# A change to a kernel

A Trainium2 kernel in raw Bass. Each change is traced through the code before it is run; then its result is given, and at the end why.

## The inputs

From the reference program:

~~~python
D_MODEL = 1024
BATCH = 1
SEQ = 256
DEPTH = 2
CHUNK = 64
N_META = 16
N_PAD = CHUNK - N_META
N_MIXERS = 2
RMS_EPS = 1e-6
L2_EPS = 1e-6
GDN_QK_HEADS = 8
GDN_V_HEADS = 16
GDN_HEAD_DIM = 128
GDN_CONV = 4
GDN_KEY_DIM = GDN_QK_HEADS * GDN_HEAD_DIM
GDN_VAL_DIM = GDN_V_HEADS * GDN_HEAD_DIM
GDN_QKV_DIM = 2 * GDN_KEY_DIM + GDN_VAL_DIM
GDN_IN = GDN_QKV_DIM + GDN_VAL_DIM + 2 * GDN_V_HEADS
ML_HEADS = 4
ML_QK_DIM = 128
ML_V_DIM = 256
ML_GATE_CAP = 15.0
ML_QK_TOT = ML_HEADS * ML_QK_DIM
ML_V_TOT = ML_HEADS * ML_V_DIM
ML_IN = 2 * ML_QK_TOT + 2 * ML_V_TOT + 2 * ML_HEADS
FFN_DIM = 2816
FFN_CONV = 3
N_GDN_LAYERS = (DEPTH + 1) // 2
N_ML_LAYERS = DEPTH // 2
DEPTH_2 = 1
MEM_LEN = 256
CHUNK_2 = 128
SG_GROUPS = 8
SG_GROUP_DIM = 64
SG_WIDTH = SG_GROUPS * SG_GROUP_DIM
MLA_HEADS = 8
MLA_NOPE = 64
MLA_ROPE = 32
MLA_V = 64
MLA_QK = MLA_NOPE + MLA_ROPE
MLA_Q_RANK = 384
MLA_KV_RANK = 256
MLA_WIDTH = MLA_HEADS * MLA_V
MEM_HEADS = 4
MEM_HEAD_DIM = 128
N_BRANCH = 3
def setup_inputs(seed=0):
    out = dict(first_inputs(seed))
    for name, value in second_inputs(seed + 1).items():
        if name != "x":
            out[name + "_2"] = value
    return out
def setup_inputs(seed=0):
    import zlib
    import numpy as np
    out = dict(_drawn_inputs(seed))
    spreads = {}
    factors = {'ffn_conv_b': 4.093,
     'ffn1_norm_2': 5.904,
     'mix_norm_2': 5.487,
     'b_gate_2': 8.0,
     'sg_ln_g_2': 22.352,
     'sg_ln_b_2': 47.763,
     'sg_b_2': 3.609,
     'mla_cq_norm_2': 8.0,
     'mla_ckv_norm_2': 8.0,
     'mla_q_norm_2': 8.0,
     'mla_k_norm_2': 8.0,
     'mem_norm_2': 8.0,
     'mem_q_norm_2': 8.0,
     'mem_k_norm_2': 8.0,
     'ffn2_norm_2': 6.057}
    for name, (base, spread) in spreads.items():
        noise = np.random.default_rng([zlib.crc32(name.encode()), seed]).standard_normal(out[name].shape)
        drawn = base * np.exp(spread * noise) if base else spread * noise
        out[name] = __import__('jax').numpy.asarray(drawn.astype(out[name].dtype))
    for name, factor in factors.items():
        out[name] = (out[name] * factor).astype(out[name].dtype)
    return out
~~~

## The kernel

This version passes the check below. Parts that the changes do not touch are left out, as marked.

~~~python
from contextlib import ExitStack
import numpy as np
import concourse.bass as bass
from concourse import mybir
F32 = mybir.dt.float32
F32R = mybir.dt.float32r
I32 = mybir.dt.int32
ALU = mybir.AluOpType
ACT = mybir.ActivationFunctionType
AX_X = mybir.AxisListType.X
P = 128
D = 1024
DB = D // P
SEQ = 256
META = 16
T = META + SEQ
TILES = [(0, META), (META, P), (META + P, P)]
HQ, HV = 8, 16
FF = 2816
FB = FF // P
ML_H = 4
MLA_H, NOPE, ROPE, QK = 8, 64, 32, 96
MEM_H = 4
# ... lines 24 to 29 left out
SLOTS = 4
SLOT = 2048
SPLIT_SLOTS = 2
WORK = 23100
BANKS = 4
PHASES = [
    ("gdn_ba", 1, 1, 1, 8, False), ("gdn_qkv", 16, 2, 1, 16, True), ("gdn_z", 8, 2, 1, 16, True), ("gdn_out", 8, 1, 1, 16, True),
# ... lines 37 to 46 stand in the diff
class Phase:
    def __init__(self, name, slabs, parts, per_product, blocks, split):
        self.name, self.slabs, self.parts, self.per_product, self.blocks, self.split = name, slabs, parts, per_product, blocks, split
        self.products = slabs * parts // per_product
        self.turn = SLOTS * per_product if parts < BANKS and per_product > 1 else SLOTS
# ... lines 52 to 54 left out
        ph = Phase(*args)
        ph.slab0, ph.product0, ph.part0, ph.word0 = slab, product, part, word
# ... lines 57 to 60 left out
        ph.end = product
        out[ph.name] = ph
    return out, slab, word
PLAN, SLABS, STREAM_WORDS = plan()
# ... lines 65 to 68 left out
    ph = SLAB_OF[n]
# ... lines 70 to 72 left out
    at = 0
# ... lines 74 to 91 left out
    def sem(self, name):
        if name not in self.sems:
            self.sems[name] = self.make_sem(name)
        return self.sems[name]
    def begin(self, name):
        self.pos[name] = 0
    def inc(self, ins, name, step=None):
        self.pos[name] = self.pos.get(name, 0) + 1
        if step is not None:
            key = (name, step)
            assert self.seen.get(key, self.pos[name]) == self.pos[name], key
            self.seen[key] = self.pos[name]
        self.seen[name] = max(self.seen.get(name, 0), self.pos[name])
        return ins.then_inc(self.sem(name), 1)
    def value(self, name, step, turn=0):
        per = self.counts.get(name, 1)
        at = per if step == "last" else self.counts.get((name, step), 1)
# ... lines 109 to 111 left out
    def at(self, name, step="last", turn=0):
        return self.sem(name), self.value(name, step, turn)
    def own(self, eng, name, turn=0):
# ... lines 115 to 117 left out
def program(nc, x_t, meta_t, mem_t, positions, stream, consts, params, sg_w_t, sg_bias, out_t, counts):
    with ExitStack() as ctx:
# ... lines 120 to 124 left out
        S = Steps(make_sem, counts)
        def sb(name, shape, dt=F32):
            return ctx.enter_context(nc.sbuf_tensor(name, shape, dt))
        ring = sb("ring", [P, SLOTS, SLOT])
# ... lines 129 to 134 left out
        hs = sb("hs", [P, DB, T])
        a = sb("a", [P, DB, T])
        mix = sb("mix", [P, DB, T])
        sq = sb("sq", [P, DB, T])
        rs = sb("rs", [P, 2, T])
# ... lines 140 to 142 left out
        ps = [ctx.enter_context(nc.psum_tensor(f"bank{i}", [P, 512], F32))[:, :] for i in range(8)]
        def cn(name, lo=0, n=None):
            at, size = CONST_COLS[name]
            return Cn[:, at + lo:at + lo + (size if n is None else n)]
# ... lines 147 to 149 left out
        def area(at, *shape, of=None):
            n = int(np.prod(shape))
            v = (work if of is None else of)[:, at:at + n]
            if len(shape) == 2:
                v = v.rearrange("p (a b) -> p a b", b=shape[1])
            if len(shape) == 3:
                v = v.rearrange("p (a b c) -> p a b c", b=shape[1], c=shape[2])
            return v
        ident, ones = cn("ident"), cn("ones")
        weights_in = [S.sem(f"weights_in{i}") for i in range(SLOTS)]
# ... lines 160 to 166 stand in the diff
                self.u = j if per_turn == 0 else i * per_turn + j
                self.at = j * size
                self.more = 0 if per_turn == 0 else i * (per_turn * size * ph.per_product)
                self.more4 = 0 if per_turn == 0 else i * (per_turn * size // BANKS)
            def ready(self, eng, m=0):
                eng.wait_ge(product_done, self.more + (self.ph.part0 + (self.at + m + 1) * self.ph.per_product))
            def bank(self, m=0):
                return ps[(self.ph.product0 + self.at + m) % BANKS]
            def free(self, ins, m=0):
                return ins.then_inc(bank_free[(self.ph.product0 + self.at + m) % BANKS], 1)
            def was_read(self, eng, m=0, before=0):
                b = self.ph.product0 + self.at + m - before
                eng.wait_ge(bank_free[b % BANKS], self.more4 + (b // BANKS + 2))
        hi_done, lo_done = S.sem("hi_done"), S.sem("lo_done")
        prepared = {"hi": 0, "lo": 0}
        def split_slab(eng, which, s, ph=None, i=None):
# ... lines 183 to 199 left out
        def each_product(eng, name, size, body, table=None, turns=None, split=None, late=None, lag=0):
# ... lines 201 to 247 left out
        def stream_pe(pe, name, x, n):
            ph = PLAN[name]
            kb = ph.blocks // ph.parts
            def slab(j, i, looped):
                nslab = ph.slab0 + j
                if ph.split:
                    done = SPLIT_AT[nslab] + 1
                    slot = (done - 1) % SPLIT_SLOTS
                    pe.wait_ge(lo_done, i * ph.turn + done if looped else done)
                else:
                    arrived = 16 * (nslab // SLOTS + 1)
                    pe.wait_ge(weights_in[nslab % SLOTS], i * (4 * ph.turn) + arrived if looped else arrived)
                for m in range(ph.parts):
                    part = j * ph.parts + m
                    b = ph.product0 + part // ph.per_product
                    free = b // BANKS + 1
                    begins, ends = part % ph.per_product == 0, part % ph.per_product == ph.per_product - 1
                    if begins:
                        pe.wait_ge(bank_free[b % BANKS], i * (ph.turn * ph.parts // ph.per_product // BANKS) + free if looped else free)
                    out = ps[b % BANKS][:, 0:n]
                    for k in range(kb):
                        at = (m * kb + k) * P
                        first, last = begins and k == 0, ends and k == kb - 1
                        kx = part % ph.per_product * kb + k
                        if ph.split:
                            hi, lo = x(m, kx)
                            pe.matmul(out, w_hi[:, slot, at:at + P], hi, start=first, stop=False)
                            pe.matmul(out, w_hi[:, slot, at:at + P], lo, start=False, stop=False)
                            mm = pe.matmul(out, w_lo[:, slot, at:at + P], hi, start=False, stop=last)
                        else:
                            mm = pe.matmul(out, ring[:, nslab % SLOTS, at:at + P], x(m, kx), start=first, stop=last)
                    mm.then_inc(product_done, 1)
            turns, done = ph.slabs // ph.turn, 0
            if turns >= 2:
                with pe.Fori(0, turns) as i:
                    for j in range(ph.turn):
                        slab(j, i, True)
                done = turns * ph.turn
            for j in range(done, ph.slabs):
                slab(j, 0, False)
        A_HI, A_LO = (area(at, DB, T, of=work_r) for at in (WORK - 2 * DB * T, WORK - DB * T))
        STEPS = 8
        def split_act(act, use, src, hi, blocks, n, ready=None):
            S.begin("x_hi")
            per = blocks // STEPS
            for i in range(STEPS):
                if ready is not None:
                    ready(per * i + per - 1)
                k = slice(per * i, per * i + per)
                S.inc(act.activation(hi[:, k, 0:n], src[:, k, 0:n], ACT.Copy), "x_hi", i)
        def split_dve(dve, use, src, hi, lo, blocks, n):
            S.begin("x_lo")
            per = blocks // STEPS
            for i in range(STEPS):
                k = slice(per * i, per * i + per)
                dve.wait_ge(*S.at("x_hi", i, use))
                S.inc(dve.tensor_tensor(lo[:, k, 0:n], src[:, k, 0:n], hi[:, k, 0:n].bitcast(F32), ALU.subtract), "x_lo", i)
        def split_input(pe, hi, lo, n, arrive=None):
# ... lines 306 to 309 left out
                    arrive(k)
                return hi[:, k, 0:n], lo[:, k, 0:n]
# ... lines 312 to 318 stand in the diff
            S.inc(act.activation(sq[:, k, 0:n], src, ACT.Square), f"{kind}_act", f"sq{k}")
        def norm_act(act, use, src, blocks, n, width, ready=None, kind="norm"):
            if src is not None:
                for k in range(blocks):
                    if ready is not None:
                        ready(k)
# ... lines 325 to 336 stand in the diff
            dve.wait_ge(*S.at(f"{kind}_act", "rms", use))
            S.inc(dve.reciprocal(rs[:, 0, 0:n], rs[:, 1, 0:n]), f"{kind}_dve", "rstd")
            dve.wait_ge(*S.at(f"{kind}_dve", "rstd", use))
            if add is not None:
                S.begin("norm_add")
            for k in range(blocks + 1):
                if k < blocks:
                    S.inc(dve.scalar_tensor_tensor(out=dst(k), in0=src(k), scalar=gain(k), in1=rs[:, 0, 0:n],
                                                   op0=ALU.mult, op1=ALU.mult), f"{kind}_dve", f"k{k}")
                if add is not None and k >= 1:
                    dve.wait_ge(*S.at(f"{kind}_dve", f"k{k - 1}", use))
                    S.inc(dve.tensor_tensor(add[1](k - 1), add[1](k - 1), dst(k - 1), ALU.add), "norm_add", k - 1)
        rrow = sb("rrow", [HV, 2, T])
        def rown_act(act, use, squares, n, rows, scale, eps):
            S.begin("rown_act")
            for src, dst in squares:
# ... lines 353 to 359 stand in the diff
            S.inc(dve.reciprocal(rrow[0:rows, 0, 0:n], rrow[0:rows, 1, 0:n]), "rown_dve", "rows")
        def rown_pe(pe, use, sqr, blocks, per_row, n, rows):
            S.begin("rown_pe")
            if use == 3:
                pe.wait_ge(*S.at("mla_act", "ksq"))
            else:
                pe.wait_ge(S.sem("rown_squares"), (1, 2, 3, 3, 5)[use])
# ... lines 367 to 373 stand in the diff
        raw_c = area(8704, 4, T + 3)
        conv_y = area(8704 + 4 * (T + 3), 4, T)
        rows_at = 8704 + 8 * T + 12
        R_BETA, R_G, R_EG, R_EGL, R_NBEG, R_X, R_Y, R_A, R_Z = range(9)
        row = [work[0:HV, rows_at + i * T:rows_at + (i + 1) * T] for i in range(9)]
# ... lines 379 to 381 left out
        bc = area(8704, 16, T)
# ... lines 383 to 398 left out
        bc0 = area(2048, 64, META, of=spare)
# ... lines 400 to 427 left out
        scratch = nc.dram_tensor("rows_scratch", (64, T), F32, kind="Internal").ap()
# ... lines 429 to 433 left out
        def on_all(ap_tensor, offset, *dims):
            return bass.AP(ap_tensor.tensor, offset, [[0, P], *[list(d) for d in dims]])
        PSA, PSB, PSC, PSD = ps[4], ps[5], ps[6], ps[7]
# ... lines 437 to 482 left out
        def cols_dve(dve):
            dve.wait_ge(*S.at("rows_pe"))
            for c, (t0, n) in enumerate(TILES):
                src = PSB[0:n, c * 64:c * 64 + 64].rearrange("p (a b) -> p a b", b=HV)
                S.inc(dve.tensor_copy(colv[0:n, c, :, :], src[:, 0:3, :]), "cols_dve")
                S.inc(dve.tensor_copy(colb[0:n, c, :], src[:, 3, :]), "cols_dve")
        CONV_AHEAD = 4
        at, n = PARAM_COLS["gdn_conv"]
        gdn_taps = Pm[:, at:at + n].rearrange("p (b t) -> p b t", t=4)
        def qkv_act(act):
# ... lines 493 to 515 left out
        def bank(c, i):
            return ps[4 * (c % 2) + i]
# ... lines 518 to 523 left out
        def down(v, n):
            return v.unsqueeze(2).broadcast_to([v.shape[0], v.shape[1], n])
# ... lines 526 to 537 stand in the diff
                else:
                    pool.wait_ge(*S.at("first_pe", f"Y{l - 1}"))
                inc(pool.tensor_tensor(c0["Am"], c0["A0T"], over(lvl[0:META, l, 0:META], HV), ALU.mult), f"Am{l}")
# ... lines 541 to 547 stand in the diff
            own()
            inc(dve.tensor_tensor(c0["dec"], c0["dec"], down(colv[0:META, 0, 1, :], META), ALU.subtract), "diff")
# ... lines 550 to 575 left out
                inc(dve.tensor_copy(St0[:, 4 * b:4 * b + 4, :], tile4(ps[b])), "S" if b else None)
# ... lines 577 to 592 left out
                inc(act.activation(St0[:, 4 * b:4 * b + 4, :], tile4(ps[b]), ACT.Copy), "S" if b == 3 else None)
        def first_pe(pe):
# ... lines 595 to 631 left out
            for h in range(HV):
                mm = pe.matmul(ps[6][:, h * META:(h + 1) * META], vb0[0:META, h, :], c0["attn"][:, h, :], start=True, stop=True)
            inc(mm, "o")
# ... lines 635 to 648 stand in the diff
        def ahead_diff(dve, t):
# ... lines 650 to 671 left out
        def group_pool(pool, g, last):
# ... lines 673 to 681 left out
            for l in range(2, L1):
                for c in CHUNKS:
                    pool.wait_ge(*S.at("scan_pe", f"Y{c}.{l - 1}", g))
                    on_level(c, l)
# ... lines 686 to 692 stand in the diff
            inc = lambda ins, step=None: S.inc(ins, "scan_dve", step)
# ... lines 694 to 697 left out
            half = lambda v, i: tile4(v)[:, 2 * i:2 * i + 2, :]
# ... lines 699 to 739 left out
            inc(dve.tensor_tensor(St2, St2, tile4(bank(1, 3)), ALU.add), "S")
# ... lines 741 to 1096 left out
        def ml_norm_pool(pool):
            pool.wait_ge(*S.at("rown_dve", "rows", 2))
            pool.dma_start(scr_h, rrow[0:ML_H, 0, :]).then_inc(S.sem("ml_norm_out"), 16)
            pool.wait_ge(S.sem("ml_norm_out"), 16)
            pool.dma_start(mbc, on_all(scr_h, 0, (T, ML_H), (1, T))).then_inc(S.sem("ml_norm_in"), 16)
        def ml_gate_dve(dve):
            S.inc(dve.tensor_tensor(mlT[:, 16:24, :], hT, mlT[:, 16:24, :], ALU.mult), "mlg_dve")
        def ml_norm_dve(dve):
            dve.wait_ge(S.sem("ml_norm_in"), 16)
            S.own(dve, "mlg_dve")
            for k in range(8):
# ... lines 1108 to 1151 stand in the diff
                un.was_read(act, 1, before=8)
                un.free(act.activation(sg2[un.j % 4], un.bank()[:, 0:SEQ], ACT.Silu))
            each_product(act, name, 2, body, ACT.Silu, split="hi")
        def up_dve(dve, name):
            def body(un):
                un.ready(dve, 1)
                un.was_read(dve, 0)
                dve.wait_ge(*S.at("hid_pool", turn=un.u + (FB if name == "up3" else 0)))
                un.free(dve.tensor_tensor(h2_new[:, un.j % 4, :], un.bank(1)[:, 0:SEQ], sg2[un.j % 4], ALU.mult), 1)
            each_product(dve, name, 2, body, split="lo")
        def up_pool2(pool, name):
            def body(un):
                turn = un.u + (FB if name == "up3" else 0) + 4
# ... lines 1165 to 1184 left out
        def phase_read(eng, name, upto=None):
            ph = PLAN[name]
            total = ph.products if upto is None else upto
            for j in range(max(0, total - 4), total):
                Unit(ph, 1, j, 0, 0).was_read(eng)
# ... lines 1190 to 1193 left out
        qmT = area(u_at + 3072, MEM_H, SEQ)
        ckvT = area(u_at + 4096, 2, SEQ)
        gat = area(u_at + 4608, 24, SEQ)
        br_at = u_at + 4608 + 6144
# ... lines 1198 to 1202 left out
        def in_act(act):
            for name, fn, dst in (("in_uv", ACT.Gelu, lambda j: (uT if j < 4 else vT)[:, j % 4, :]),
                                  ("in_cq_kr", ACT.Copy, lambda j: cqT[:, j, :]),
                                  ("in_qm", ACT.Copy, lambda j: qmT[:, j, :]),
# ... lines 1207 to 1212 stand in the diff
        Wsg = area(0, 8, P)
        sg_tok = area(1024, 2, 512)
# ... lines 1215 to 1290 left out
        sq_k = sq2[:, 0:2048].rearrange("p (a b) -> p a b", b=SEQ)
# ... lines 1292 to 1326 left out
        def mla_in_pe(pe):
# ... lines 1328 to 1331 left out
            pe.wait_ge(weights_in[slot], 16 * (MV.slab0 // SLOTS + 1))
            for m in range(2):
                b = MV.product0 + m
                pe.wait_ge(bank_free[b % BANKS], b // BANKS + 1)
                for k in range(2):
                    mm = pe.matmul(ps[b % BANKS][:, :], ckvn[:, k, m * P:(m + 1) * P], ring[:, slot, k * 512:(k + 1) * 512],
# ... lines 1338 to 1343 stand in the diff
                    pe.wait_ge(*S.at("rown_act", "root", 3))
                if i >= 2:
                    pe.wait_ge(*S.at("mla_dve", f"rope{i - 2}"))
# ... lines 1347 to 1371 left out
        def mla_rope_dve(dve):
# ... lines 1373 to 1377 left out
            for i in range(8):
# ... lines 1379 to 1382 left out
                inc(dve.tensor_tensor(x, x, both(trig[0:QK, 3, :]), ALU.mult))
# ... lines 1384 to 1389 stand in the diff
            pool.wait_ge(*S.at("rown_dve", "rows", 3))
            pool.dma_start(scr_q, rrow[:, 0, 0:SEQ]).then_inc(S.sem("mla_rows_out"), 16)
# ... lines 1392 to 1399 stand in the diff
                for x, gain, off in ((qmT, "mq_norm", 0), (kmem, "mk_norm", 4)):
                    S.inc(dve.scalar_tensor_tensor(out=x[:, h, :], in0=x[:, h, :], scalar=pm(gain), in1=sq_q[:, off + h, :],
                                                   op0=ALU.mult, op1=ALU.mult), "memq_dve")
# ... lines 1403 to 1408 stand in the diff
        def attention(eng, engine, kind):
            causal = kind == "mla"
            H = MLA_H if causal else MEM_H
            scale = (QK if causal else P) ** -0.5
            rows = QK if causal else P
            inc = lambda ins, step=None: S.inc(ins, f"{kind}att_{engine}", step)
            wait = lambda other, step: eng.wait_ge(*S.at(f"{kind}att_{other}", step))
# ... lines 1416 to 1424 left out
            if engine == "pe":
                def scores(h):
                    if h >= 2:
                        wait(*(("dve", f"read{h - 2}") if causal else ("act", f"e{h - 2}")))
# ... lines 1429 to 1431 left out
                scores(0)
# ... lines 1433 to 1438 stand in the diff
                    for i in range(2):
# ... lines 1440 to 1479 left out
            if engine == "act":
# ... lines 1481 to 1490 left out
                for h in range(H + 1):
                    if h < H:
                        st = soft[:, h % 2]
                        wait("dve", f"n{h}")
                        for i, (lo, hi) in enumerate(part):
                            src = prob[h % 2] if causal else ps[4 + h % 2]
                            inc(eng.activation(prob[h % 2][:, lo:hi], src[:, lo:hi], ACT.Exp, bias=st[:, 1, i:i + 1], scale=scale,
# ... lines 1498 to 1503 stand in the diff
            def body(un):
# ... lines 1505 to 1522 left out
        H1 = lambda k: hs[:, k, :]
        A1 = lambda k: a[:, k, :]
        M1 = lambda k: mix[:, k, :]
        H2 = lambda k: h2[:, k, :]
        A2 = lambda k: a[:, k, 0:SEQ]
        gain = lambda name, base=0: (lambda k: pm(name, base + k))
# ... lines 1529 to 1534 stand in the diff
            for n, ph in enumerate(SLAB_OF):
                size = ph.blocks * P
                if n - SLOTS in SPLIT_AT:
                    sp.wait_ge(lo_done, SPLIT_AT[n - SLOTS] + 1)
                elif n >= SLOTS:
                    sp.wait_ge(product_done, done_value(n - SLOTS))
                sp.dma_start(ring[:, n % SLOTS, 0:size],
                             stream[word:word + P * size].rearrange("(p c) -> p c", p=P)).then_inc(weights_in[n % SLOTS], 16)
                word += P * size
            phase_read(sp, "down3")
            sp.dma_start(out_t.rearrange("(k p) t -> p k t", p=P), h2).then_inc(S.sem("out_stored"), 16)
# ... lines 1546 to 1553 stand in the diff
            ml_pool(pool)
# ... lines 1555 to 1562 left out
            memq_pool(pool)
# ... lines 1564 to 1573 stand in the diff
            qkv_act(act)
            act.wait_ge(*S.at("qkv_act", turn=31 + CONV_AHEAD))
# ... lines 1576 to 1584 left out
            for layer in range(2):
                if layer:
# ... lines 1587 to 1593 left out
                    split_act(act, 5, hT, ML_HI, 8, T, ready=lambda k: act.wait_ge(*S.at("mln_dve", k)))
                    evac_mix_act(act, "ml_out", 5)
                norm_act(act, 1 + 4 * layer, None, 8, T, D)
                norm_act(act, 2 + 4 * layer, H1, 8, T, D, ready=lambda k: act.wait_ge(*S.at("norm_add", k, 2 * layer)))
                act.wait_ge(*S.at("ffn_zero", turn=layer))
                split_act(act, 3 + 3 * layer, a, A_HI, 8, T, ready=normed(act, 2 + 4 * layer))
# ... lines 1600 to 1614 stand in the diff
            norm_act(act, 0, lambda k: ckvT[:, k, :], 2, SEQ, 256, kind="ckv")
# ... lines 1616 to 1628 stand in the diff
        def _(dve):
            for i in range(BANKS):
                dve.memset(rs[:, 0, 4 * i:4 * i + 4], 0.0).then_inc(bank_free[i], 1)
            dve.memset(raw_c[:, :, 0:3], 0.0).then_inc(S.sem("qkv_dve"), CONV_AHEAD * 3)
            dve.memset(rs[:, 0, 16:20], 0.0).then_inc(S.sem("qkv_act"), CONV_AHEAD)
            dve.memset(rs[:, 0, 20:24], 0.0).then_inc(S.sem("up_dve"), 2 * 4)
            dve.memset(rs[:, 0, 32:36], 0.0).then_inc(S.sem("gate_dve"), 4 * 2)
            dve.memset(rs[:, 0, 36:40], 0.0).then_inc(S.sem("hid_pool"), 4 * 2)
            dve.memset(rs[:, 0, 24:28], 0.0).then_inc(S.sem("up_act"), 2)
            dve.memset(rs[:, 0, 28:32], 0.0).then_inc(S.sem("up_pool"), 2 * 3)
            for i in range(BANKS):
                dve.wait_ge(bank_free[i], 1)
            dve.wait_ge(S.sem("up_pool"), 6)
            dve.wait_ge(S.sem("qkv_act"), CONV_AHEAD)
# ... lines 1643 to 1645 left out
            dve.wait_ge(S.sem("up_dve"), 8)
# ... lines 1647 to 1653 stand in the diff
            rows_dve(dve)
# ... lines 1655 to 1665 left out
            for layer in range(2):
# ... lines 1667 to 1685 left out
                conv_up_dve(dve, layer)
# ... lines 1687 to 1703 stand in the diff
            norm_dve(dve, 0, SEQ, lambda k: cqT[:, k, :], gain("cq_norm"), lambda k: cqn[:, k, :], 3, kind="cq")
# ... lines 1705 to 1707 left out
            mla_in_dve(dve)
# ... lines 1709 to 1721 stand in the diff
        @block.tensor
# ... lines 1723 to 1728 stand in the diff
            stream_pe(pe, "gdn_qkv", a_parts(0, T), T)
# ... lines 1730 to 1736 left out
            for layer in range(2):
# ... lines 1738 to 1748 left out
                norm_pe(pe, 2 + 4 * layer, 8, T)
# ... lines 1750 to 1763 stand in the diff
            norm_pe(pe, 0, 3, SEQ, kind="cq")
# ... lines 1765 to 1767 left out
            pe.wait_ge(*S.at("mla_dve", "heads"))
# ... lines 1769 to 1775 stand in the diff
            pe.wait_ge(*S.at("mematt_act", "o3"))
# ... lines 1777 to 1783 stand in the diff
def stream_layout(w):
    parts = []
    def cat(columns_, kb, per_slab):
        blocks = np.stack([c.reshape(kb, P, P) for c in columns_])
        m = blocks.shape[0]
        blocks = blocks.reshape(m // per_slab, per_slab * kb, P, P).transpose(0, 2, 1, 3)
        parts.append(np.ascontiguousarray(blocks).reshape(-1))
    def split(x):
        return [x[:, i:i + P] for i in range(0, x.shape[1], P)]
    def pad(x, places):
        out = np.zeros((x.shape[0], P), x.dtype)
        for at, src in places:
# ... lines 1796 to 1799 left out
        cat([b for pair in zip(g, u) for b in pair], DB, 2)
# ... lines 1801 to 1810 left out
    cat([pad(mi, [(0, mi[:, o4:o4 + ML_H]), (32, mi[:, o4 + ML_H:])])], DB, 1)
# ... lines 1812 to 1820 stand in the diff
    cat(split(wi[:, 1024:1408]) + [pad(wi, [(NOPE, wi[:, 1664:1696])])], DB, 2)
# ... lines 1822 to 1826 left out
    kpart = np.stack([pad(ukv, [(0, ukv[:, P * h:P * h + NOPE])]).reshape(2, P, P) for h in range(MLA_H)])
# ... lines 1828 to 1833 stand in the diff
    ffn(w["ffn2_w_gu_2"][0], w["ffn2_w_down_2"][0])
# ... lines 1835 to 1837 left out
def const_layout():
# ... lines 1839 to 1841 left out
        at, n = CONST_COLS[name]
# ... lines 1843 to 1856 left out
    half = ROPE // 2
# ... lines 1858 to 1862 left out
    row_of = np.zeros((P, 31))
# ... lines 1864 to 1877 left out
        at, n = PARAM_COLS[name]
# ... lines 1879 to 1892 left out
    for name, src in (("ffn1_norm", "ffn1_norm_2"), ("mix_norm", "mix_norm_2"), ("ffn2_norm", "ffn2_norm_2"), ("mem_norm", "mem_norm_2"),
                      ("b_gate", "b_gate_2"), ("sg_g", "sg_ln_g_2"), ("sg_b", "sg_ln_b_2"), ("cq_norm", "mla_cq_norm_2"),
                      ("ckv_norm", "mla_ckv_norm_2"), ("mq_norm", "mem_q_norm_2"), ("mk_norm", "mem_k_norm_2")):
# ... lines 1896 to 1924 left out
~~~

## The check

Each version is built for the chip and then run in the instruction-level simulator with its race detector on. The run must end, and the outputs must be finite and agree with the reference within bounds. A version can fail by a data race, a semaphore race, a deadlock, NaN or inf, wrong values, a read of memory that it has not written, or a refusal by the build. The simulator fills memory that was never written with NaN and refuses most reads of bytes that still belong to an earlier tile. The race detector takes semaphore waits and drains, with what follows from them, as order. Queue order serves between TensorE's matmuls and transposes, except in the row-tile case below; on another engine it does not order a compute instruction's write after an earlier compute instruction's read, whatever the distance. It also counts as data races, when nothing orders them, two engines on one PSUM bank and 32-partition quadrant, reads included; two matmuls from different row tiles of one tiling mode into one bank and quadrant; and two Pool instructions in which different Q7 cores both read or both write the same 16 partitions, the cores being counted from each operand's start partition. A wait on an engine's compute instruction covers its earlier compute instructions. Most reads of SBUF or PSUM bytes last written under another tensor's name are refused, padding included.

## Change 1, to the kernel above

~~~diff
--- before.py
+++ after.py
@@ -37,10 +37,10 @@
     ("up0", 22, 2, 1, 16, True), ("down0", 16, 1, 2, 11, True),
     ("ml_gates", 1, 1, 1, 8, False), ("ml_in", 12, 2, 1, 16, True), ("ml_out", 4, 2, 1, 16, True),
     ("up1", 22, 2, 1, 16, True), ("down1", 16, 1, 2, 11, True),
-    ("mem_k", 2, 2, 1, 16, False), ("mem_v", 2, 2, 1, 16, False),
     ("up2", 22, 2, 1, 16, True), ("down2", 16, 1, 2, 11, True),
     ("in_uv", 4, 2, 1, 16, True), ("in_cq_kr", 2, 2, 1, 16, True), ("in_qm", 2, 2, 1, 16, True), ("in_ckv", 1, 2, 1, 16, True),
     ("in_gates", 12, 2, 1, 16, True), ("mla_q", 2, 4, 1, 12, False), ("mla_k", 1, 8, 1, 16, False), ("mla_v", 1, 2, 1, 8, False),
+    ("mem_k", 2, 2, 1, 16, False), ("mem_v", 2, 2, 1, 16, False),
     ("branches", 8, 3, 1, 12, False), ("mix_out", 4, 2, 1, 16, False),
     ("up3", 22, 2, 1, 16, True), ("down3", 16, 1, 2, 11, True),
 ]
@@ -160,7 +160,7 @@
         product_done = S.sem("product_done")
         bank_free = [S.sem(f"bank_free{i}") for i in range(BANKS)]
         small_in = S.sem("small_in")
-        x_in = S.sem("x_in")
+        x_in = [S.sem(f"x_in{half}") for half in range(2)]
         class Unit:
             def __init__(self, ph, size, j, i, per_turn):
                 self.j, self.ph = j, ph
@@ -312,7 +312,7 @@
             return x
         def by_step(pe, use, per=1):
             return lambda k: pe.wait_ge(*S.at("x_lo", k // per, use)) if k % per == 0 else None
-        STAT = ps[4]
+        stat = {"norm": ps[4], "cq": ps[4], "ckv": ps[4], "mem": ps[7]}
         def square(act, k, src, n, kind="norm"):
             if k == 0:
                 S.begin(f"{kind}_act")
@@ -325,12 +325,14 @@
                     square(act, k, src(k), n, kind)
             act.preload_act_table(ACT.Sqrt)
             act.wait_ge(*S.at(f"{kind}_pe", "sums", use))
-            S.inc(act.activation(rs[:, 1, 0:n], STAT[:, 0:n], ACT.Sqrt, bias=cn("eps"), scale=1.0 / width), f"{kind}_act", "rms")
+            if use == 0 and kind == "norm":
+                act.wait_ge(S.sem("small_in"), 32)
+            S.inc(act.activation(rs[:, 1, 0:n], stat[kind][:, 0:n], ACT.Sqrt, bias=cn("eps"), scale=1.0 / width), f"{kind}_act", "rms")
         def norm_pe(pe, use, blocks, n, kind="norm"):
             S.begin(f"{kind}_pe")
             for k in range(blocks):
                 pe.wait_ge(*S.at(f"{kind}_act", f"sq{k}", use))
-                mm = pe.matmul(STAT[:, 0:n], ones, sq[:, k, 0:n], start=(k == 0), stop=(k == blocks - 1))
+                mm = pe.matmul(stat[kind][:, 0:n], ones, sq[:, k, 0:n], start=(k == 0), stop=(k == blocks - 1))
             S.inc(mm, f"{kind}_pe", "sums")
         def norm_dve(dve, use, n, src, gain, dst, blocks, add=None, kind="norm"):
             S.begin(f"{kind}_dve")
@@ -353,7 +355,7 @@
                 act.activation(dst, src, ACT.Square).then_inc(S.sem("rown_squares"), 1)
             act.preload_act_table(ACT.Sqrt)
             act.wait_ge(*S.at("rown_pe", "sums", use))
-            S.inc(act.activation(rrow[0:rows, 1, 0:n], ps[4][0:rows, 0:n], ACT.Sqrt, bias=eps[0:rows, :], scale=scale), "rown_act", "root")
+            S.inc(act.activation(rrow[0:rows, 1, 0:n], ps[7 if use == 4 else 4][0:rows, 0:n], ACT.Sqrt, bias=eps[0:rows, :], scale=scale), "rown_act", "root")
         def rown_dve(dve, use, n, rows):
             S.begin("rown_dve")
             dve.wait_ge(*S.at("rown_act", "root", use))
@@ -367,7 +369,7 @@
             for k in range(blocks):
                 src = sqr(k)
                 h = k // per_row
-                mm = pe.matmul(ps[4][0:rows, 0:n], cn("row_of", 15 - h, rows)[0:src.shape[0], :], src,
+                mm = pe.matmul(ps[7 if use == 4 else 4][0:rows, 0:n], cn("row_of", 15 - h, rows)[0:src.shape[0], :], src,
                                start=(k == 0), stop=(k == blocks - 1))
             S.inc(mm, "rown_pe", "sums")
         qkv = area(0, 32, T)
@@ -526,12 +528,18 @@
         def first_pool(pool):
             inc = lambda ins, step=None: S.inc(ins, "first_pool", step)
             pool.wait_ge(*S.at("rows_dve", "rows"))
+            for q, src in ((1, row[R_BETA]), (2, row[R_G]), (3, row[R_EG])):
+                pool.dma_start(scratch[16 * q:16 * q + 16, :], src).then_inc(S.sem("scan_rows_out"), 16)
+            pool.wait_ge(S.sem("scan_rows_out"), 48)
+            pool.wait_ge(*S.at("cols_dve"))
+            pool.wait_ge(*S.at("qkv_act", turn=31 + CONV_AHEAD))
+            pool.dma_start(bc0[:, 16:64, :], on_all(scratch, 16 * T, (T, 48), (1, META))).then_inc(S.sem("first_rows_in"), 16)
+            fetch_gate_rows(pool, 0)
             pool.wait_ge(*S.at("rown_dve", "rows", 0))
-            for q, src in enumerate((rrow[:, 0, :], row[R_BETA], row[R_G], row[R_EG])):
-                pool.dma_start(scratch[16 * q:16 * q + 16, :], src).then_inc(S.sem("scan_rows_out"), 16)
+            pool.dma_start(scratch[0:16, :], rrow[:, 0, :]).then_inc(S.sem("scan_rows_out"), 16)
             pool.wait_ge(S.sem("scan_rows_out"), 64)
-            pool.dma_start(bc0, on_all(scratch, 0, (T, 64), (1, META))).then_inc(S.sem("first_rows_in"), 16)
-            fetch_rows(pool, 0)
+            pool.dma_start(bc0[:, 0:16, :], on_all(scratch, 0, (T, 16), (1, META))).then_inc(S.sem("first_rows_in"), 16)
+            fetch_norm_rows(pool, 0)
             for l in range(1, L0):
                 if l == 1:
                     pool.wait_ge(*S.at("first_dve", "XT0"))
@@ -541,7 +549,7 @@
         def first_dve(dve):
             inc = lambda ins, step=None: S.inc(ins, "first_dve", step)
             own = lambda: S.own(dve, "first_dve")
-            dve.wait_ge(S.sem("first_rows_in"), 16)
+            dve.wait_ge(S.sem("first_rows_in"), 32)
             inc(dve.tensor_tensor(kn0, qkv[:, 8:16, 0:META], bc0[:, 8:16, :], ALU.mult))
             inc(dve.tensor_tensor(qn0, qkv[:, 0:8, 0:META], bc0[:, 0:8, :], ALU.mult), "kn")
             inc(dve.tensor_tensor(c0["dec"], bc0[0:META, 32:48, :], over(cn("causal")[0:META, 0:META], HV), ALU.add))
@@ -635,14 +643,15 @@
             for h in range(HV):
                 mm = pe.matmul(ps[h // 4][:, h % 4 * P:(h % 4 + 1) * P], ktl0[0:META, h, :], vb0[0:META, h, :], start=True, stop=True)
             inc(mm, "S")
-        def fetch_rows(pool, t):
-            pool.dma_start(bc[:, 0:2, :], on_all(scratch, t * (2 * T), (T, 2), (1, T))).then_inc(S.sem("bc_in"), 16)
-            pool.dma_start(bc[:, 2:4, :], on_all(scratch, t * (2 * T) + 8 * T, (T, 2), (1, T))).then_inc(S.sem("bc_in"), 16)
+        def fetch_gate_rows(pool, t):
             pool.dma_start(bc[:, 4:16, :].rearrange("p (a b) t -> p a b t", b=4),
                            on_all(scratch, t * (4 * T) + 16 * T, (16 * T, 3), (T, 4), (1, T))).then_inc(S.sem("bc_in"), 16)
+        def fetch_norm_rows(pool, t):
+            pool.dma_start(bc[:, 0:4, :].rearrange("p (a b) t -> p a b t", b=2),
+                           on_all(scratch, t * (2 * T), (8 * T, 2), (T, 2), (1, T))).then_inc(S.sem("bc_in"), 16)
         def ahead_kn(dve, t):
             S.begin("ahead_dve")
-            dve.wait_ge(S.sem("bc_in"), t * 48 + 48)
+            dve.wait_ge(S.sem("bc_in"), t * 32 + 32)
             qk = work[:, 0:16 * T].rearrange("p (s g h t) -> p s g h t", s=2, h=2, t=T)
             S.inc(dve.tensor_tensor(qn, qk[:, 0, t, :, :], bc[:, 0:2, :], ALU.mult), "ahead_dve")
             S.inc(dve.tensor_tensor(kn, qk[:, 1, t, :, :], bc[:, 2:4, :], ALU.mult), "ahead_dve", "kn")
@@ -686,7 +695,8 @@
                 if l == 3 and not last:
                     pool.wait_ge(*S.at("scan_dve", "decayed", g))
                     pool.wait_ge(*S.at("scan_pool", "qd", g))
-                    fetch_rows(pool, g + 1)
+                    fetch_gate_rows(pool, g + 1)
+                    fetch_norm_rows(pool, g + 1)
             if not last:
                 ahead_beta(pool, g + 1)
         def group_dve(dve, g, last):
@@ -1108,44 +1118,38 @@
                 S.inc(dve.scalar_tensor_tensor(out=hT[:, k, :], in0=mlT[:, 16 + k, :], scalar=pm("ml_norm", k), in1=mbc[:, k // 2, :],
                                                op0=ALU.mult, op1=ALU.mult), "mln_dve", k)
         h2 = hs[:, :, META:T]
-        mem_sb = area(0, DB, SEQ)
-        memn = area(2048, DB, SEQ)
-        kmem = area(4096, MEM_H, SEQ)
-        vmem = area(5120, 2, 512)
+        memn = area(4096, DB, SEQ)
+        kmem = mix[:, :, :].rearrange("p a b -> p (a b)")[:, 0:1024].rearrange("p (a b) -> p a b", b=SEQ)
+        vmem = mix[:, :, :].rearrange("p a b -> p (a b)")[:, 1024:2048].rearrange("p (a b) -> p a b", b=512)
         keep_at = 6144
         hid2_hi, hid2_lo = (area(keep_at + i * FB * SEQ, FB, SEQ, of=work_r) for i in range(2))
         sg2 = [area(keep_at + 2 * FB * SEQ + i * SEQ, SEQ) for i in range(4)]
         h2_new = mix[:, 0:4, 0:SEQ]
         def mem_pool(pool):
             pool.wait_ge(*S.at("norm_add", 7, 3))
-            pool.dma_start(mem_sb, mem_t.rearrange("(k p) t -> p k t", p=P)).then_inc(S.sem("mem_in"), 16)
-        def mem_act(act):
+            pool.dma_start(memn, mem_t.rearrange("(k p) t -> p k t", p=P)).then_inc(S.sem("mem_in"), 16)
+        def mem_squares(act):
             act.wait_ge(S.sem("mem_in"), 16)
-            norm_act(act, 8, lambda k: mem_sb[:, k, :], 8, SEQ, D)
-            ph = PLAN["mem_k"]
+            for k in range(DB):
+                square(act, k, memn[:, k, :], SEQ, "mem")
+        def mem_k_act(act):
             for j in range(4):
-                un = Unit(ph, 1, j, 0, 0)
+                un = Unit(PLAN["mem_k"], 1, j, 0, 0)
                 un.ready(act)
                 un.free(act.activation(kmem[:, j, :], un.bank()[:, 0:SEQ], ACT.Copy))
-            for j in range(4):
-                un = Unit(PLAN["mem_v"], 1, j, 0, 0)
-                un.ready(act)
-                un.free(act.activation(vmem[:, j % 2, j // 2 * SEQ:(j // 2 + 1) * SEQ], un.bank()[:, 0:SEQ], ACT.Copy))
-        def mem_pe(pe):
-            norm_pe(pe, 8, 8, SEQ)
-            pe.wait_ge(*S.at("norm_dve", "k7", 8))
-            stream_pe(pe, "mem_k", lambda m, k: memn[:, k, :], SEQ)
+        def mem_v_act(act, j):
+            un = Unit(PLAN["mem_v"], 1, j, 0, 0)
+            un.ready(act)
+            un.free(act.activation(vmem[:, j % 2, j // 2 * SEQ:(j // 2 + 1) * SEQ], un.bank()[:, 0:SEQ], ACT.Copy))
+        def mem_v_pe(pe, j):
             ph = PLAN["mem_v"]
-            for half in range(2):
-                n = ph.slab0 + half
-                pe.wait_ge(weights_in[n % SLOTS], 16 * (n // SLOTS + 1))
-                for m in range(2):
-                    b = ph.product0 + 2 * half + m
-                    pe.wait_ge(bank_free[b % BANKS], b // BANKS + 1)
-                    for k in range(8):
-                        mm = pe.matmul(ps[b % BANKS][:, 0:SEQ], memn[:, k, m * P:(m + 1) * P], ring[:, n % SLOTS, k * SEQ:(k + 1) * SEQ],
-                                       start=(k == 0), stop=(k == 7))
-                    mm.then_inc(product_done, 1)
+            n, b = ph.slab0 + j // 2, ph.product0 + j
+            pe.wait_ge(weights_in[n % SLOTS], 16 * (n // SLOTS + 1))
+            pe.wait_ge(bank_free[b % BANKS], b // BANKS + 1)
+            for k in range(8):
+                mm = pe.matmul(ps[b % BANKS][:, 0:SEQ], memn[:, k, j % 2 * P:(j % 2 + 1) * P], ring[:, n % SLOTS, k * SEQ:(k + 1) * SEQ],
+                               start=(k == 0), stop=(k == 7))
+            mm.then_inc(product_done, 1)
         def up_act(act, name):
             def body(un):
                 un.ready(act)
@@ -1207,6 +1211,7 @@
                                   ("in_ckv", ACT.Copy, lambda j: ckvT[:, j, :])):
                 each_product(act, name, 1, lambda un, fn=fn, dst=dst: (
                     un.ready(act), un.free(act.activation(dst(un.j), un.bank()[:, 0:SEQ], fn))), turns=0, split="hi")
+            mem_squares(act)
             each_product(act, "in_gates", 1, lambda un: (
                 un.ready(act), un.free(act.activation(gat[:, un.j, :], un.bank()[:, 0:SEQ], ACT.Sigmoid, bias=pm("b_gate", un.j)))),
                 turns=0, split="hi")
@@ -1338,6 +1343,8 @@
                                    start=(k == 0), stop=(k == 1))
                 mm.then_inc(product_done, 1)
             rown_pe(pe, 3, lambda k: (sq_q if k < 8 else sq_k)[0:QK, k % 8, :], 16, 1, SEQ, 16)
+            stream_pe(pe, "mem_k", lambda m, k: memn[:, k, :], SEQ)
+            rown_pe(pe, 4, lambda k: mem_sq[:, k, :], 8, 1, SEQ, 8)
             for i in range(8):
                 if i == 0:
                     pe.wait_ge(*S.at("mla_dve", "gained"))
@@ -1384,6 +1391,8 @@
                 own()
                 inc(dve.tensor_tensor(x, x, tmp, ALU.add))
                 own()
+                if i == 3:
+                    rown_dve(dve, 4, SEQ, 8)
                 inc(dve.tensor_tensor(x, x, (sq_q if i < 4 else sq_k)[0:QK, 2 * i % 8:2 * i % 8 + 2, :], ALU.mult), "heads" if i == 7 else None)
             own()
         def mla_pool(pool):
@@ -1392,8 +1401,9 @@
             pool.wait_ge(S.sem("mla_rows_out"), 16)
             pool.dma_start(sq_q, on_all(scr_q, 0, (SEQ, 8), (1, SEQ))).then_inc(S.sem("mla_rows_in"), 16)
             pool.dma_start(sq_k, on_all(scr_q, 8 * SEQ, (SEQ, 8), (1, SEQ))).then_inc(S.sem("mla_rows_in"), 16)
+        mem_sq = area(br_at + 1024, 8, SEQ)
         def memq_act(act):
-            rown_act(act, 4, [(qmT, sq_k[:, 0:4, :]), (kmem, sq_k[:, 4:8, :])], SEQ, 8, 1.0 / P, cn("eps"))
+            rown_act(act, 4, [(qmT, mem_sq[:, 0:4, :]), (kmem, mem_sq[:, 4:8, :])], SEQ, 8, 1.0 / P, cn("eps"))
         def memq_dve(dve):
             dve.wait_ge(S.sem("mem_rows_in"), 16)
             for h in range(4):
@@ -1403,6 +1413,7 @@
             S.own(dve, "memq_dve")
         def memq_pool(pool):
             pool.wait_ge(*S.at("rown_dve", "rows", 4))
+            pool.wait_ge(*S.at("mla_dve", "heads"))
             pool.dma_start(scr_c, rrow[0:8, 0, 0:SEQ]).then_inc(S.sem("mem_rows_out"), 16)
             pool.wait_ge(S.sem("mem_rows_out"), 16)
             pool.dma_start(sq_q, on_all(scr_c, 0, (SEQ, 8), (1, SEQ))).then_inc(S.sem("mem_rows_in"), 16)
@@ -1433,6 +1444,8 @@
                 for h in range(H):
                     if h + 1 < H:
                         scores(h + 1)
+                    if causal and h < 4:
+                        mem_v_pe(eng, h)
                     wait("dve", f"p{h}")
                     if h >= 1:
                         wait("act", f"pt{h - 1}")
@@ -1498,6 +1511,8 @@
                                                accum_out=st[:, 2, i:i + 1]), f"e{h}" if i else None)
                     if h >= 1:
                         finish(h - 1)
+                    if causal and 1 <= h <= 4:
+                        mem_v_act(eng, h - 1)
         merged = area(u_at, 8, SEQ)
         def branches_dve(dve):
             t1 = [mix2[:, i * SEQ:(i + 1) * SEQ] for i in range(2)]
@@ -1529,6 +1544,10 @@
         normed = lambda eng, use: (lambda k: eng.wait_ge(*S.at("norm_dve", f"k{k}", use)))
         @block.sync
         def _(sp):
+            for half in range(2):
+                rows = slice(half * D // 2, (half + 1) * D // 2)
+                sp.dma_start(hs[:, half * DB // 2:(half + 1) * DB // 2, META:T],
+                             x_t[rows, :].rearrange("(k p) t -> p k t", p=P)).then_inc(x_in[half], 16)
             sp.dma_start(Cn[:, :], consts).then_inc(S.sem("small_in"), 16)
             sp.dma_start(Pm[:, :], params).then_inc(S.sem("small_in"), 16)
             word = 0
@@ -1546,8 +1565,7 @@
             sp.wait_ge(S.sem("out_stored"), 16)
         @block.gpsimd
         def _(pool):
-            pool.dma_start(hs[:, :, META:T], x_t.rearrange("(k p) t -> p k t", p=P)).then_inc(S.sem("x_in"), 16)
-            pool.dma_start(hs[:, :, 0:META], meta_t.rearrange("(k p) t -> p k t", p=P)).then_inc(S.sem("x_in"), 16)
+            pool.dma_start(hs[:, :, 0:META], meta_t.rearrange("(k p) t -> p k t", p=P)).then_inc(S.sem("meta_in"), 16)
             scan_pool(pool)
             gate_pool(pool)
             conv_up_pool(pool, 0)
@@ -1564,10 +1582,9 @@
             up_pool2(pool, "up3")
         @block.scalar
         def _(act):
-            act.wait_ge(S.sem("small_in"), 32)
-            act.wait_ge(S.sem("x_in"), 32)
+            act.wait_ge(S.sem("meta_in"), 16)
             act.wait_ge(S.sem("group_out"), 1)
-            norm_act(act, 0, H1, 8, T, D)
+            norm_act(act, 0, H1, 8, T, D, ready=lambda k: act.wait_ge(x_in[k // (DB // 2)], 16))
             split_act(act, 0, a, A_HI, 8, T, ready=normed(act, 0))
             prepare(act, "hi", "gdn_qkv")
             rows_act(act)
@@ -1600,15 +1617,15 @@
                 conv_up_act(act, layer)
                 evac_mix_act(act, f"down{layer}", 3 + 4 * layer)
                 norm_act(act, 3 + 4 * layer, None, 8, T, D)
-            mem_act(act)
             prepare(act, "hi", "up2")
-            norm_act(act, 9, H2, 8, SEQ, D)
-            split_act(act, 7, a, A_HI, 8, SEQ, ready=normed(act, 9))
+            norm_act(act, 8, H2, 8, SEQ, D)
+            split_act(act, 7, a, A_HI, 8, SEQ, ready=normed(act, 8))
             up_act(act, "up2")
             residual_squares(act, "down2", "hi")
-            norm_act(act, 10, None, 8, SEQ, D)
-            split_act(act, 8, a, A_HI, 8, SEQ, ready=normed(act, 10))
+            norm_act(act, 9, None, 8, SEQ, D)
+            split_act(act, 8, a, A_HI, 8, SEQ, ready=normed(act, 9))
             in_act(act)
+            norm_act(act, 0, None, 8, SEQ, D, kind="mem")
             sg_act(act)
             norm_act(act, 0, lambda k: cqT[:, k, :], 3, SEQ, 384, kind="cq")
             act.wait_ge(*S.at("cq_dve", "k2", 0))
@@ -1616,13 +1633,14 @@
             rope_act(act)
             mla_in_act(act)
             rown_act(act, 3, [], SEQ, 16, 1.0 / QK, cn("eps"))
+            mem_k_act(act)
+            memq_act(act)
             attention(act, "act", "mla")
-            memq_act(act)
             attention(act, "act", "mem")
             prepare(act, "hi", "up3")
             residual_squares(act, "mix_out", None)
-            norm_act(act, 11, None, 8, SEQ, D)
-            split_act(act, 9, a, A_HI, 8, SEQ, ready=normed(act, 11))
+            norm_act(act, 10, None, 8, SEQ, D)
+            split_act(act, 9, a, A_HI, 8, SEQ, ready=normed(act, 10))
             up_act(act, "up3")
             each_product(act, "down3", 1, nothing, split="hi")
         @block.vector
@@ -1647,7 +1665,9 @@
             dve.memset(rs[:, 1, :], 0.0).then_inc(S.sem("group_out"), 1)
             dve.wait_ge(S.sem("group_out"), 1)
             dve.wait_ge(S.sem("small_in"), 32)
-            dve.wait_ge(S.sem("x_in"), 32)
+            for half in range(2):
+                dve.wait_ge(x_in[half], 16)
+            dve.wait_ge(S.sem("meta_in"), 16)
             norm_dve(dve, 0, T, H1, gain("norm_w", 0), A1, 8)
             split_dve(dve, 0, a, A_HI, A_LO, 8, T)
             prepare(dve, "lo", "gdn_qkv")
@@ -1687,17 +1707,16 @@
                 each_product(dve, f"down{layer}", 1, nothing, split="lo")
                 mix_was_read(dve, f"down{layer}")
                 norm_dve(dve, 3 + 4 * layer, T, M1, gain("norm_w", (4 * layer + 3) * DB), M1, 8, add=(2 * layer + 1, H1))
-            dve.wait_ge(S.sem("mem_in"), 16)
-            norm_dve(dve, 8, SEQ, lambda k: mem_sb[:, k, :], gain("mem_norm"), lambda k: memn[:, k, :], 8)
             prepare(dve, "lo", "up2")
-            norm_dve(dve, 9, SEQ, H2, gain("ffn1_norm"), A2, 8)
+            norm_dve(dve, 8, SEQ, H2, gain("ffn1_norm"), A2, 8)
             split_dve(dve, 7, a, A_HI, A_LO, 8, SEQ)
             up_dve(dve, "up2")
             down_dve(dve, "down2")
-            norm_dve(dve, 10, SEQ, H2, gain("mix_norm"), A2, 8)
+            norm_dve(dve, 9, SEQ, H2, gain("mix_norm"), A2, 8)
             split_dve(dve, 8, a, A_HI, A_LO, 8, SEQ)
             for name in ("in_uv", "in_cq_kr", "in_qm", "in_ckv", "in_gates"):
                 each_product(dve, name, 1, nothing, split="lo")
+            norm_dve(dve, 0, SEQ, lambda k: memn[:, k, :], gain("mem_norm"), lambda k: memn[:, k, :], 8, kind="mem")
             phase_read(dve, "in_uv")
             sg_dve(dve)
             phase_read(dve, "in_ckv")
@@ -1709,13 +1728,12 @@
             rown_dve(dve, 3, SEQ, 16)
             mla_rope_dve(dve)
             attention(dve, "dve", "mla")
-            rown_dve(dve, 4, SEQ, 8)
             memq_dve(dve)
             attention(dve, "dve", "mem")
             branches_dve(dve)
             mix_out_dve(dve)
             prepare(dve, "lo", "up3")
-            norm_dve(dve, 11, SEQ, H2, gain("ffn2_norm"), A2, 8)
+            norm_dve(dve, 10, SEQ, H2, gain("ffn2_norm"), A2, 8)
             split_dve(dve, 9, a, A_HI, A_LO, 8, SEQ)
             up_dve(dve, "up3")
             down_dve(dve, "down3")
@@ -1723,6 +1741,7 @@
         def _(pe):
             from_a = lambda m, k: a[:, k, :]
             a_parts = lambda use, n: split_input(pe, A_HI, A_LO, n, by_step(pe, use))
+            pe.wait_ge(S.sem("small_in"), 32)
             norm_pe(pe, 0, 8, T)
             pe.wait_ge(*S.at("norm_dve", "k7", 0))
             stream_pe(pe, "gdn_ba", from_a, T)
@@ -1750,14 +1769,14 @@
                 stream_pe(pe, f"up{layer}", a_parts(3 + 3 * layer, T), T)
                 stream_pe(pe, f"down{layer}", hidden_input(pe, hid_hi, hid_lo, T, "up_pool", FB * layer + 2), T)
                 norm_pe(pe, 3 + 4 * layer, 8, T)
-            mem_pe(pe)
-            norm_pe(pe, 9, 8, SEQ)
+            norm_pe(pe, 8, 8, SEQ)
             stream_pe(pe, "up2", a_parts(7, SEQ), SEQ)
             stream_pe(pe, "down2", hidden_input(pe, hid2_hi, hid2_lo, SEQ, "hid_pool", 4), SEQ)
-            norm_pe(pe, 10, 8, SEQ)
+            norm_pe(pe, 9, 8, SEQ)
             in_x = a_parts(8, SEQ)
             for name in ("in_uv", "in_cq_kr", "in_qm", "in_ckv", "in_gates"):
                 stream_pe(pe, name, in_x, SEQ)
+            norm_pe(pe, 0, 8, SEQ, kind="mem")
             phase_read(pe, "in_uv")
             sg_pe(pe)
             pe.wait_ge(*S.at("sg_dve", "y3"))
@@ -1769,7 +1788,6 @@
             phase_read(pe, "mla_k")
             phase_read(pe, "mla_v")
             attention(pe, "pe", "mla")
-            rown_pe(pe, 4, lambda k: sq_k[:, k, :], 8, 1, SEQ, 8)
             pe.wait_ge(*S.at("memq_dve"))
             attention(pe, "pe", "mem")
             pe.wait_ge(*S.at("mlaatt_act", "o7"))
@@ -1777,7 +1795,7 @@
             stream_pe(pe, "branches", lambda m, k: yT[m % 3][:, k, :], SEQ)
             pe.wait_ge(*S.at("merge_dve"))
             stream_pe(pe, "mix_out", lambda m, k: merged[:, k, :], SEQ)
-            norm_pe(pe, 11, 8, SEQ)
+            norm_pe(pe, 10, 8, SEQ)
             stream_pe(pe, "up3", a_parts(9, SEQ), SEQ)
             stream_pe(pe, "down3", hidden_input(pe, hid2_hi, hid2_lo, SEQ, "hid_pool", FB + 4), SEQ)
     return S.seen
@@ -1812,9 +1830,6 @@
     cat(split(mi[:, :o4]), DB, 2)
     cat(split(w["ml_w_out"][0]), DB, 2)
     ffn(w["ffn_w_up"][1], w["ffn_w_down"][1])
-    mk = w["mem_w_kv_2"][0]
-    cat(split(mk[:, :512]), DB, 2)
-    parts.append(np.ascontiguousarray(mk[:, 512:].reshape(DB, P, 2, SEQ).transpose(2, 1, 0, 3)).reshape(-1))
     ffn(w["ffn1_w_gu_2"][0], w["ffn1_w_down_2"][0])
     wi = w["w_in_2"][0]
     cat(split(wi[:, 0:1024]), DB, 2)
@@ -1828,6 +1843,9 @@
     kpart = kpart.reshape(16, P, P).transpose(1, 0, 2).reshape(P, 16 * P)
     vpart = ukv.reshape(2, P, MLA_H, 2, NOPE)[:, :, :, 1, :].reshape(2, P, 512).transpose(1, 0, 2).reshape(P, 1024)
     parts += [kpart.reshape(-1), vpart.reshape(-1)]
+    mk = w["mem_w_kv_2"][0]
+    cat(split(mk[:, :512]), DB, 2)
+    parts.append(np.ascontiguousarray(mk[:, 512:].reshape(DB, P, 2, SEQ).transpose(2, 1, 0, 3)).reshape(-1))
     br = [split(w[n][0]) for n in ("w_branch_a_2", "w_branch_b_2", "w_branch_c_2")]
     cat([b[c] for c in range(DB) for b in br], 4, 3)
     cat(split(w["w_out_2"][0]), DB, 2)
~~~

### Trace

1. Hunks in order.
- PHASES: mem_k and mem_v (4 slabs, 8 products) move behind mla_v.
- `x_in` becomes two semaphores.
- `stat`: bank 7 for kind "mem". norm_act waits small_in before its first Sqrt.
- rown_act and rown_pe use ps[7] at use 4.
- first_pool: gate rows are stored and fetched before the norm rows. first_rows_in goes to 32 and bc_in to 32 per group.
- memn goes to work 4096..6144, kmem and vmem to mix. mem_act and mem_pe are cut up.
- in_act gains mem_squares. mla_in_pe gains mem_k and rown_pe(4). The rope loop gains rown_dve(4) at i == 3. memq squares go to mem_sq.
- Attention "mla" gains mem_v on PE and Activation.
- x loads go to SP, with meta_in on Pool. Norm uses are renumbered. The stream layout follows PHASES.

2. Product counts. Up to down1: 57 (gdn), 101, 109, 110, 134, 142, 186, 194. After the change up2 starts at 194, and then 238, 246, 254, 258, 262, 264, 288, 296, 304, 306. mem_k is 306..309, mem_v 310..313, branches start at 314 as before. The phases between move by 8 products and 4 slabs, both multiples of 4, so their banks and slots stay. Stream order is mla k and v parts, mk, branches: it matches PHASES.

3. Bank counts for the moved phases. Product 306 is bank 2 and waits 306 // 4 + 1 = 77, which needs 302 (mla_k) freed. 308 (bank 0) needs 304 (mla_v 0) freed. 310 (bank 2) waits 78: 306 freed by mem_k_act. 313 (bank 1) waits for 309. Every one of those frees comes from earlier work, and no cycle forms. On Activation, `mem_v_act(eng, h - 1)` at h = 1..4 needs products that PE issues at h = 0..3 ahead of `wait("dve", f"p{h}")`. This closes.

4. Start of the kernel. SP writes hs[:, 0:4] and hs[:, 4:8], one DMA per semaphore. Activation waits `x_in[k // (DB // 2)]`, k = 3 on the first and k = 4 on the second. Pool writes the META columns and Activation waits meta_in. `ones` is covered by PE's small_in wait and `eps` by the wait at use 0. DVE waits on all of them. Closed.

5. first_pool. scan_rows_out reaches 48 before the gate fetch and 64 before the norm fetch; both are full totals of what was issued. bc is work 8704..13056, and its part 4:16 starts at 9792, over raw_c (to 9804), conv_y and the row buffers. The row stores are waited for, `S.at("cols_dve")` follows the row transposes, and the qkv_act wait at turn 35 covers the last turn of the conv. bc0's 16:64 part is written before rown use 0 has finished; what else lies in `spare` then is in left-out lines. bc_in: 2 DMAs a group, `t * 32 + 32`, agrees.

6. memn. The DMA writes 4096..6144 after norm_add 7 of use 3. The old kmem and vmem held exactly 4096..6144 until the memory attention, so later phases stayed out of it. Is PE's read of the normalised memn ordered, now that the k7 wait is gone? PE waits sg_dve y3 before the mla part, and sg_dve follows norm_dve(kind="mem") on DVE. A wait on a compute instruction covers earlier compute instructions of that engine. The squares read memn before the in-place write, because DVE waits mem_act "rms". Closed.

7. rs and sq. Does the "cq" Sqrt overwrite rs[:, 1] before DVE reads it for "mem"? The cq sums come from PE after its sg_dve y3 wait, which is past that reciprocal. Closed. sq is rewritten only after Activation has waited for the mem sums. Bank 7 in sg_pe: the lines are left out.

8. vmem and kmem. PE reads kmem after memq_dve. It reads vmem after waits that lead back to Activation's "mem" attention, later on that engine than mem_v_act(3). branches_dve writes mix2[0:512] after all memory scores have been read. Closed as far as printed.

9. rrow at use 4. Writers and readers of slot 1 are
`S.inc(act.activation(rrow[0:rows, 1, 0:n], ps[7 if use == 4 else 4]...` and
`S.inc(dve.reciprocal(rrow[0:rows, 0, 0:n], rrow[0:rows, 1, 0:n]), "rown_dve", "rows")`.
Before the change the whole mla attention stood between use 3 and use 4. Now Activation runs rown_act(3), mem_k_act, memq_act. Is its use 4 write to rrow[0:8, 1, 0:256] held until DVE's use 3 reciprocal has read rrow[0:16, 1, 0:256]?

10. Activation's waits between the two roots: mem_k_act has four `un.ready(act)`, all on product_done. rown_act(4) has two squares without waits, a table preload, then `S.at("rown_pe", "sums", 4)`. None names a DVE semaphore, so an order could only come through PE.

11. PE's waits after rown_pe(3): stream_pe mem_k waits weights_in and bank_free; rown_pe(4) waits rown_squares >= 5, raised by Activation. The bank_free values need 302..305 freed. Whichever engine frees them does so in the mla_in evacuation, and DVE's is mla_in_dve, ahead of `rown_dve(dve, 3, SEQ, 16)`. weights_in comes from SP, which waits product_done of mla_q, mla_k and mla_v slabs. PE's waits on "gained", on root 3 and on rope{i-2} all stand in the loop after rown_pe(4).

12. The other side: rown_dve(3) raises "rows", which only mla_pool takes up, at `S.at("rown_dve", "rows", 3)`; the result returns to DVE through mla_rows_in. No path leads from it to Activation before root 4. DVE reads slot 1 while nothing holds the Activation write: a write after read across engines, unordered. In time the read will usually come first, since four copies, two squares and the matmuls lie between, but the detector counts order, not time.

13. Slot 0 of rrow: rown_dve(4) at i == 3 overwrites rrow[0:8, 0], which the scr_q DMA reads. The i = 0 multiply already needs sq_q from mla_rows_in, which Pool starts only after mla_rows_out 16. Closed. sq_q is rewritten by memq_pool only after "heads". Closed.

14. mem_sq at br_at + 1024 is read by rown_pe(4) before attention results can be stored; PE order and attention waits cover that. Bank 7 is read by root 4 before PE passes mla_dve "heads", which follows rown_dve(4). Closed.

15. Weighing: counts, banks and the stream layout hold, and no cycle shows. The one fault that printed lines establish is the unordered pair on rrow slot 1 between DVE's use 3 reciprocal and Activation's use 4 Sqrt, present on every schedule. The early bc0 and bank 7 uses remain unseen and would also be data races. The forecast is a data race.

Verdict before the run: it fails with a data race (chance of passing: 12 in 100).

### Result

The version failed with a data race.

~~~text
RaceCondition: Single-core race (core 0)
WRITE(hs) without proper synchronization with prior op READ(hs) which is Activation instruction #816, but this WRITE is only synchronized with Activation instructions through #815.
Prior Instruction I-3275 : ACT Activation out=[dt.float32@sq_set:[[2176, 128], [1, 256]]] in=[dt.float32@hs_set+16:[[2176, 128], [1, 256]], 0, 1, 0] func=ActivationFunctionType.Square  update:S[norm_act]++1
Current Instruction I-5915 : DVE TensorTensor wait:S[norm_dve]>=65 out=[dt.float32@hs_set:[[2176, 128], [1, 272]]] in=[dt.float32@hs_set:[[2176, 128], [1, 272]], dt.float32@mix_set:[[2176, 128], [1, 272]]] op=AluOpType.add  update:S[norm_add]++1
~~~

## Trying a fix

DVE's add `hs[:, 0, 0:272] += mix` waits norm_dve 65 = 7*9 + 2, so it is k0 of norm use 7. Activation's Square #816 reads hs[:, 0, 16:272]: `norm_act(act, 8, H2, 8, SEQ, D)`. It must read the sums, yet has no `ready`. Before, mem_act's mem_in wait led back through mem_pool to norm_add step 7, turn 3; deleting `mem_act(act)` removed that order. Each square needs `S.at("norm_add", k, 3)`; this also orders norm_dve 8's reads behind the adds, through rms. The mem_squares call stands too late to help. A second order lost by moving work is that of steps 9 to 12: root 4 may overwrite rrow slot 1 under DVE's use 3 reciprocal. memq_act therefore waits for "rows" of use 3.

~~~diff
--- before.py
+++ after.py
@@ -1404,4 +1404,5 @@
         mem_sq = area(br_at + 1024, 8, SEQ)
         def memq_act(act):
+            act.wait_ge(*S.at("rown_dve", "rows", 3))
             rown_act(act, 4, [(qmT, mem_sq[:, 0:4, :]), (kmem, mem_sq[:, 4:8, :])], SEQ, 8, 1.0 / P, cn("eps"))
         def memq_dve(dve):
@@ -1619,5 +1620,5 @@
                 norm_act(act, 3 + 4 * layer, None, 8, T, D)
             prepare(act, "hi", "up2")
-            norm_act(act, 8, H2, 8, SEQ, D)
+            norm_act(act, 8, H2, 8, SEQ, D, ready=lambda k: act.wait_ge(*S.at("norm_add", k, 3)))
             split_act(act, 7, a, A_HI, 8, SEQ, ready=normed(act, 8))
             up_act(act, "up2")
~~~

Every square of use 8 now follows its add, whose own inputs never depend on use 8. The second wait is safe from deadlock: DVE's use 3 reciprocal needs root 3, issued earlier on Activation. No counter gains an increment. The remaining risk is a fault hidden so far after norm 8: the left-out users of bank 7, of mix under kmem and vmem, and of the area under mem_sq. Passing is somewhat likelier than not. Chance of passing: 62 in 100.

The patched version failed with a data race.

~~~text
RaceCondition: Single-core race (core 0)
READ(mix) without proper synchronization with prior op WRITE(mix) which is Activation instruction #1019, but this READ is only synchronized with Activation instructions through #1018.
Prior Instruction I-3690 : ACT Activation wait:S[product_done]>=331 out=[dt.float32@mix_set:[[2176, 128], [1, 256]]] in=[dt.float32@bank2_set:[[512, 128], [1, 256]], 0, 1, 0] func=ActivationFunctionType.Copy  update:S[bank_free2]++1
Current Instruction I-3699 : ACT Activation out=[dt.float32@work_set+18944:[[23100, 128], [1, 1024]]] in=[dt.float32@mix_set:[[2176, 128], [1, 1024]], 0, 1, 0] func=ActivationFunctionType.Square  update:S[rown_squares]++1
~~~

### A second try, on top of the first

The hs race is gone; the run now shows a fault it hid. Product_done 331 is mem_k's first copy: 306 earlier products, 24 extra parts of the three down phases, plus one. Activation #1019 writes mix[0:256], kmem's block 0, from bank 2; the Square writing work+18944, mem_sq[:, 4:8], reads kmem's 1024 columns. Both are Activation, and its waits reach only #1018: product_done orders PE and queue order is not counted. Change 1 put `memq_act(act)` straight behind `mem_k_act(act)`; formerly a whole attention stood between. The copies' own completions increment bank_free, so `phase_read(act, "mem_k")` before the squares waits 78, 78, 79, 79 on banks 2, 3, 0, 1 and covers all four.

~~~diff
--- before.py
+++ after.py
@@ -1405,4 +1405,5 @@
         def memq_act(act):
             act.wait_ge(*S.at("rown_dve", "rows", 3))
+            phase_read(act, "mem_k")
             rown_act(act, 4, [(qmT, mem_sq[:, 0:4, :]), (kmem, mem_sq[:, 4:8, :])], SEQ, 8, 1.0 / P, cn("eps"))
         def memq_dve(dve):
~~~

The four counts are reached by copies that Activation has already issued, so the wait cannot deadlock, and it covers every kmem block. The frees of products 310 to 313 come later on Activation, so no uncounted increment races with it. What remains unseen is later: bank 7 around root 4, other uses of mix while kmem and vmem live there, and mem_sq against attention storage. Those left-out lines carry the remaining risk. Chance of passing: 66 in 100.

The patched version passed the check.

The run confirms that the `norm_add` wait and `phase_read(act, "mem_k")` order the two reported pairs, a cure, though not tried on a chip. No message named rrow, so `S.at("rown_dve", "rows", 3)` was not tested alone. That wait is needed by the root; standing before the squares, both it and `phase_read` also hold the qmT square, which needs neither. That overlap is given up; the moved phases stay.

## Why change 1 failed

What protected H2 before the change was `mem_act(act)`: the DMA that it waited for could start only after the last add of layer 1. Now Activation leaves `norm_act(act, 7, None, ...)`, whose wait is on PE's sums, and nothing printed holds the squares of use 8 for the adds. The rule is that of the Trainium skill's architecture overview: engines synchronise only through semaphores. On a chip, squares of `hs` taken before the add would give a wrong RMS scale (not run).

The second pair lies on one engine. By the check's terms queue order does not serve between Activation instructions, so a read of bytes that an earlier copy wrote needs a drain or a wait that covers that copy's completion. The Trainium skill's VectorE page, under the DRAIN, reports stale same-engine reads without a semaphore, a ScalarE accumulator output taken as the next `scale` among them. It also reports that one intervening DVE op removed them. Here the `qmT` square stands between the last kmem copy and the read, so the run shows a missing order and not wrong values on a chip.

The trace in hindsight. The verdict was right, but its cause was not the reported one: the first run names `hs`, the second `mix`, where kmem lies, and neither names `rrow`. No step asked what Activation lost with `mem_act(act)`; step 6 handled the `mem_in` chain only for memn. Step 10 passed "two squares without waits" without asking about kmem, which Activation has just written, and step 8 checked kmem only for PE, so its "Closed as far as printed" is false. Step 15 is false in "The one fault that printed lines establish": both reported pairs are printed too. The early bc0 and bank 7 uses, which step 15 leaves unseen, raise no race in the check: the patched version leaves them alone and passes. Steps 9 to 12 found a further pair, which the patched version orders by a wait at the head of `memq_act`.

To carry over. When a block is moved or removed, list each wait that it held or stood behind, and ask which reads and writes relied on that wait. Count those ordered only through a DMA started after another engine's last write, and reads of the engine's own earlier results.
